# A change to a kernel

A Trainium2 kernel in Tile for eight cores. Each change is traced through the code before it is run; then its result is given, and at the end why.

## The inputs

From the reference program:

~~~python
D_MODEL = 1024
BATCH = 1
SEQ = 1024
DEPTH = 2
N_MIXERS = 2
N_ATTN_LAYERS = (DEPTH + 1) // 2
N_HGRN_LAYERS = DEPTH // 2
ATTN_HEAD_DIM = 64
ATTN_HEADS = D_MODEL // ATTN_HEAD_DIM
DILATED_PATTERNS = ((128, 1), (512, 4), (2048, 16))
N_GROUPS = len(DILATED_PATTERNS)
ROPE_THETA = 10000.0
HGRN_EXPAND = 128
HGRN_HEADS = D_MODEL // HGRN_EXPAND
HGRN_DK = HGRN_EXPAND
HGRN_DV = D_MODEL // HGRN_HEADS
HGRN_CHUNK = 64
D_FF = 4 * D_MODEL
LN_EPS = 1e-5
RMS_EPS = 1e-6
DEEPNORM_ALPHA = (2 * DEPTH) ** 0.25
DEEPNORM_BETA = (8 * DEPTH) ** -0.25
kernel_name = 'hybrid_dilated_attn_hgrn2_deepnorm'
F32 = jnp.float32
_drawn_inputs = setup_float32
def setup_float32(seed: int = 0) -> dict:
    key = jax.random.key(0)
    ks = jax.random.split(key, 13)
    d_attn_in = N_GROUPS * 3 * ATTN_HEADS * ATTN_HEAD_DIM
    d_attn_out = ATTN_HEADS * ATTN_HEAD_DIM
    d_hgrn_in = 2 * HGRN_HEADS * HGRN_DK + HGRN_HEADS * HGRN_DV
    d_hgrn_out = HGRN_HEADS * HGRN_DV
    nrm = lambda k, shape, scale: jax.random.normal(k, shape, F32) * scale
    return {
        'x': nrm(ks[0], (BATCH, SEQ, D_MODEL), 1.0),
        'attn_w_in': nrm(ks[1], (N_ATTN_LAYERS, D_MODEL, d_attn_in), D_MODEL ** -0.5),
        'attn_w_out': nrm(ks[2], (N_ATTN_LAYERS, d_attn_out, D_MODEL), d_attn_out ** -0.5 * DEEPNORM_BETA),
        'hgrn_w_in': nrm(ks[3], (N_HGRN_LAYERS, D_MODEL, d_hgrn_in), D_MODEL ** -0.5),
        'hgrn_w_out': nrm(ks[4], (N_HGRN_LAYERS, d_hgrn_out, D_MODEL), d_hgrn_out ** -0.5 * DEEPNORM_BETA),
        'hgrn_norm_g': 1.0 + nrm(ks[5], (N_HGRN_LAYERS, d_hgrn_out), 0.02),
        'lb_logits': nrm(ks[6], (DEPTH, HGRN_HEADS * HGRN_DK), 0.1),
        'ln_mix_g': 1.0 + nrm(ks[7], (DEPTH, D_MODEL), 0.02),
        'ln_mix_b': nrm(ks[8], (DEPTH, D_MODEL), 0.02),
        'ln_ffn_g': 1.0 + nrm(ks[9], (DEPTH, D_MODEL), 0.02),
        'ln_ffn_b': nrm(ks[10], (DEPTH, D_MODEL), 0.02),
        'ffn_w_up': nrm(ks[11], (DEPTH, D_MODEL, D_FF), D_MODEL ** -0.5),
        'ffn_w_down': nrm(ks[12], (DEPTH, D_FF, D_MODEL), D_FF ** -0.5 * DEEPNORM_BETA),
    }
def setup_float32(seed=0):
    import zlib
    import numpy as np
    out = dict(_drawn_inputs(seed))
    spreads = {}
    factors = {'hgrn_norm_g': 60.239, 'lb_logits': 8.0}
    for name, (base, spread) in spreads.items():
        noise = np.random.default_rng([zlib.crc32(name.encode()), seed]).standard_normal(out[name].shape)
        drawn = base * np.exp(spread * noise) if base else spread * noise
        out[name] = __import__('jax').numpy.asarray(drawn.astype(out[name].dtype))
    for name, factor in factors.items():
        out[name] = (out[name] * factor).astype(out[name].dtype)
    return out
def setup_inputs():
    return {k: jnp.asarray(v).astype(jnp.bfloat16) for k, v in setup_float32(0).items()}
~~~

## The kernel

This version passes the check below. Parts that the changes do not touch are left out, as marked.

~~~python
import math
import ml_dtypes
import numpy as np
import concourse.bass as bass
from concourse import mybir
from concourse.kernels.custom_comms.mesh import (
    tile_mesh_allgather_device,
    tile_mesh_alltoall_device,
)
BF = mybir.dt.bfloat16
F32 = mybir.dt.float32
ACTF = mybir.ActivationFunctionType
ALU = mybir.AluOpType
GROUPS = [list(range(8))]
D = 1024
ALPHA = float(4 ** 0.25)
NEG = -1.0e30
BIG = 3.0e38
RING = 11
def input_shard_spec():
    return {}
def _consts():
# ... lines 23 to 27 left out
    ident = np.eye(128)
# ... lines 29 to 53 left out
def kernel(tc, ins, outs):
# ... lines 55 to 59 left out
    pid = nc.sync.partition_id()
    pe, dve, act, pool_e = nc.tensor, nc.vector, nc.scalar, nc.gpsimd
    from contextlib import ExitStack
    with ExitStack() as es:
        cp = es.enter_context(tc.sbuf_pool(name="const", bufs=1))
        ring = es.enter_context(tc.sbuf_pool(name="ring", bufs=RING))
        pp = es.enter_context(tc.psum_pool(name="ps", bufs=1))
        def ps(shape, dt, tag, bufs, name):
            return pp.tile(shape, dt, tag=tag, bufs=bufs, name=name)
        def ps_pj(shape=(128, 512), dt=F32, name="pj"):
            return ps(list(shape), dt, "pj", 3, name)
        def ps_sc(shape=(128, 512), dt=F32, name="sc"):
            return ps(list(shape), dt, "sc", 2, name)
        ctab = cp.tile([128, cdata.shape[1]], BF, name="ctab")
        def cs(n):
            return ctab[:, offs[n][0] : offs[n][0] + offs[n][1]]
        nc.scalar.dma_start(out=ctab[:, 0:256], in_=cdram[:, 0:256])
        ident, rot, cosT, sinT = cs(0), cs(1), cs(2), cs(3)
        madd, mmin, madd2, mmin2, hmask = cs(4), cs(5), cs(6), cs(7), cs(8)
        xhat = cp.tile([128, 1024], BF, name="xhat")
        xT = cp.tile([128, 8, 128], BF, name="xT")
        actT = cp.tile([128, 8, 128], BF, name="actT")
        small = es.enter_context(tc.sbuf_pool(name="small", bufs=2))
        def load_out_chunks(w):
            res = []
            for h in range(2):
                t = ring.tile([128, 8, 512], BF, tag="w", name="wo")
                nc.sync.dma_start(
                    out=t[:],
                    in_=w[:, h * 512 : (h + 1) * 512].rearrange("(k p) n -> p k n", p=128),
                )
                res.append(t)
            return res
        loads = []
        def after(b, a):
            tc.add_manual_dep(
                b.ins if hasattr(b, "ins") else b, (a.ins if hasattr(a, "ins") else a).name,
                mybir.DependencyInfo(mybir.DependencyClass.Sync, mybir.DependencyReason.DATA),
                reason="order",
            )
        def load_up(w):
            res = []
            for c in range(8):
                t = ring.tile([128, 8, 512], BF, tag="w", name="wu")
                loads.append(nc.sync.dma_start(
                    out=t[:],
                    in_=w[:, c * 512 : (c + 1) * 512].rearrange("(k p) n -> p k n", p=128),
                ))
                res.append(t)
            return res
        def load_down(w):
            res = []
            for h in range(2):
                for c in range(4):
                    t = ring.tile([128, 8, 512], BF, tag="w", name="wd")
                    nc.sync.dma_start(
                        out=t[:],
                        in_=w[c * 1024 : (c + 1) * 1024, h * 512 : (h + 1) * 512].rearrange(
                            "(k p) n -> p k n", p=128
                        ),
                    )
                    res.append(t)
            return res
        def ln_stats(y):
            st = small.tile([128, 2, 6], F32, name="st")
            for h in range(2):
                dve.bn_stats(out=st[:, h, :], in_=y[:, h * 512 : (h + 1) * 512])
            mv = small.tile([128, 2], F32, name="mv")
            dve.bn_aggr(out=mv[:], in_=st[:])
            ve = small.tile([128, 1], F32, name="ve")
            dve.tensor_scalar(out=ve[:], in0=mv[:, 1:2], scalar1=1e-5 / ALPHA ** 2, scalar2=None,
                              op0=ALU.add)
            rs = small.tile([128, 1], F32, name="rs")
            pool_e.tensor_tensor(out=rs[:], in0=ve[:], in1=mhalf[:, 0:1], op=ALU.pow)
            nb = small.tile([128, 1], F32, name="nb")
            dve.scalar_tensor_tensor(
                out=nb[:], in0=mv[:, 0:1], scalar=-1.0, in1=rs[:], op0=ALU.mult, op1=ALU.mult
            )
            return mv, rs, nb
        def ln_to_xT(y, gT, bT):
            mv, rs, nb = ln_stats(y)
            act.activation(
                out=xhat[:, 0:512], in_=y[:, 0:512], func=ACTF.Identity, bias=nb[:], scale=rs[:]
            )
            dve.tensor_scalar(
                out=xhat[:, 512:1024], in0=y[:, 512:1024], scalar1=rs[:], scalar2=nb[:],
                op0=ALU.mult, op1=ALU.add,
            )
            for half in (1, 0):
                pt = (ps_pj if half else ps_sc)((128, 4, 128), BF, "xtp")
                for i in range(4):
                    k = half * 4 + i
                    pe.transpose(out=pt[:, i, :], in_=xhat[:, k * 128 : (k + 1) * 128],
                                 identity=ident)
                for i in range(4):
                    k = half * 4 + i
                    if half:
                        dve.tensor_scalar(
                            out=xT[:, k, :], in0=pt[:, i, :], scalar1=gT[:, k : k + 1],
                            scalar2=bT[:, k : k + 1], op0=ALU.mult, op1=ALU.add,
                        )
                    else:
                        act.activation(
                            out=xT[:, k, :], in_=pt[:, i, :], func=ACTF.Identity,
                            bias=bT[:, k : k + 1], scale=gT[:, k : k + 1],
                        )
        def residual(y, h):
            for k in range(4 * h, 4 * h + 4):
                pe.matmul(out=y[:, k * 128 : (k + 1) * 128], lhsT=xT[:, k, :], rhs=ident,
                          start=(k % 4 == 0), stop=False, skip_group_check=True)
        def out_proj(aT, wch, xrows=None):
            y = ps([128, 1024], F32, "o", 1, "y")
            for h in range(2):
                sl = slice(h * 512, (h + 1) * 512)
                if xrows is not None:
                    pe.matmul(out=y[:, sl], lhsT=ident, rhs=xrows[:, sl], start=True, stop=False,
                              skip_group_check=True)
                else:
                    residual(y, h)
                for k in range(8):
                    pe.matmul(
                        out=y[:, sl], lhsT=aT[:, k, :], rhs=wch[h][:, k, :],
                        start=False, stop=(k == 7), skip_group_check=True,
                    )
            return y
        def ffn(wu, wd):
            for c in range(8):
# ... lines 187 to 193 left out
                r = small.tile([128, 4, 128], BF, name="relu")
                act.activation(out=r[:], in_=hp[:], func=ACTF.Relu)
                dve.scalar_tensor_tensor(
                    out=hT[:, c * 4 : (c + 1) * 4, :], in0=r[:], scalar=1.0 / ALPHA, in1=r[:],
                    op0=ALU.mult, op1=ALU.mult,
                )
            y = ps([128, 1024], F32, "o", 1, "y2")
            for h in range(2):
                residual(y, h)
                for c in range(4):
                    for k in range(8):
                        pe.matmul(
                            out=y[:, h * 512 : (h + 1) * 512], lhsT=hT[:, c * 8 + k, :],
                            rhs=wd[h * 4 + c][:, k, :],
                            start=False, stop=(c == 3 and k == 7), skip_group_check=True,
                        )
            return y
        mhalf = cp.tile([128, 8], F32, name="mhalf")
        dve.memset(mhalf[:], -0.5)
        nla = cp.tile([128, 1], F32, name="nla")
        dve.memset(nla[:], -math.log(ALPHA))
        lnT, lnB = {}, {}
        with ExitStack() as at:
            ap_ = at.enter_context(tc.sbuf_pool(name="attn", bufs=1))
            wk = at.enter_context(tc.sbuf_pool(name="attnwork", bufs=2))
            xaT = ap_.tile([128, 8, 1024], BF, name="xaT")
            Q = [ap_.tile([128, 1024], BF, name=f"Q{g}") for g in range(3)]
            QB = [ap_.tile([128, 1024], BF, name=f"QB{g}") for g in range(3)]
            KA = [ap_.tile([128, 2, 1024], BF, name=f"KA{g}") for g in range(3)]
            mcol = ap_.tile([128, 8, 128], BF, name="mcol")
            mraw = [ap_.tile([128, 8, 2], F32, name=f"mraw{g}") for g in range(3)]
            zero = ap_.tile([128, 128], BF, name="zero")
            wv = ap_.tile([128, 3, 8, 128], BF, name="wv")
            xa_p = at.enter_context(tc.sbuf_pool(name="attnx", bufs=1))
            xr_p = at.enter_context(tc.sbuf_pool(name="attnp", bufs=1))
            wq = xa_p.tile([128, 6, 8, 128], BF, name="wq", offset=0)
            PT = [xa_p.tile([128, 4480], BF, name=f"PT{h}", offset=8960 * h) for h in range(2)]
            xrow = xr_p.tile([128, 8, 1024], BF, name="xrow", offset=0)
            VA = [xr_p.tile([128, 8, 4, 64], BF, name=f"VA{g}", offset=4096 * g) for g in range(3)]
            negM = xr_p.tile([128, 1024], BF, name="negM", offset=12288)
            oT = xr_p.tile([128, 8, 128], BF, name="oT", offset=14336)
            act.preload_act_table_set("natural_log_exp_and_others")
            win = ins["attn_w_in"][0]
            def load_wq(j):
                g, t = j // 3, j % 3
                nc.sync.dma_start(
                    out=wv[:, g, :, :] if t == 2 else wq[:, g * 2 + t, :, :],
                    in_=win[:, bass.ds(pid * 128 + j * 1024, 128)].rearrange(
                        "(k p) n -> p k n", p=128
                    ),
                )
            def load_x(t, q):
                q.dma_start(out=xrow[:, t, :], in_=x_in[0, t * 128 : (t + 1) * 128, :])
            load_x(0, nc.sync)
            load_x(1, nc.scalar)
            load_x(2, nc.sync)
            load_x(3, nc.scalar)
            load_wq(0)
            load_x(4, nc.scalar)
            load_x(5, nc.sync)
            load_wq(1)
            load_x(6, nc.scalar)
# ... lines 256 to 260 left out
            xown = cp.tile([128, 1024], BF, name="xown")
            nc.sync.dma_start(out=xown[:], in_=x_in[0, bass.ds(pid * 128, 128), :])
            for nm in ("ln_mix_g", "ln_mix_b", "ln_ffn_g", "ln_ffn_b"):
                for l in range(2):
                    if nm.startswith("ln_ffn") and l == 1:
                        continue
                    t = cp.tile([128, 8], BF, name=f"T{nm}{l}")
                    nc.sync.dma_start(
                        out=t[:], in_=ins[nm][l].rearrange("(k p) -> p k", p=128),
                        allow_slow_non_contiguous=True,
                    )
                    tf = cp.tile([128, 8], F32, name=f"F{nm}{l}")
                    pool_e.tensor_copy(out=tf[:], in_=t[:])
                    lnT[nm, l] = tf
            gB = cp.tile([128, 1024], BF, name="gB")
            nc.sync.dma_start(out=gB[:], in_=ins["ln_ffn_g"][1].partition_broadcast(128))
            bB = cp.tile([128, 1024], BF, name="bB")
            nc.sync.dma_start(out=bB[:], in_=ins["ln_ffn_b"][1].partition_broadcast(128))
            lbt = cp.tile([128, 2], BF, name="lbt")
            nc.sync.dma_start(
                out=lbt[:],
                in_=ins["lb_logits"][:, bass.ds(pid * 128, 128)].rearrange("l p -> p l"),
                allow_slow_non_contiguous=True,
            )
            ngt = cp.tile([128, 1], BF, name="ngt")
            nc.sync.dma_start(
                out=ngt[:],
                in_=ins["hgrn_norm_g"][:, bass.ds(pid * 128, 128)].rearrange("l p -> p l"),
                allow_slow_non_contiguous=True,
            )
            w_o0 = load_out_chunks(ins["attn_w_out"][0])
            w_u0 = load_up(ins["ffn_w_up"][0])
            w_d0 = load_down(ins["ffn_w_down"][0])
            for g in range(3):
                pool_e.memset(KA[g][64:128, 0, :], 0.0)
                pool_e.memset(KA[g][0:64, 1, :], 0.0)
                if g == 0:
                    pool_e.memset(mcol[:], 0.0)
                    pool_e.memset(zero[:], 0.0)
            for t in range(8):
                pt = (ps_pj if t % 2 == 0 else ps_sc)((128, 8, 128), BF, "xtp")
                for k in range(8):
                    pe.transpose(
# ... lines 304 to 307 left out
                )
            def cols(apx, g, tile, half=None):
                if g == 0:
                    return apx[:, tile * 128 : (tile + 1) * 128]
                if g == 1:
                    r, b = tile % 4, tile // 4
                    return apx.rearrange("p (n r) -> p r n", r=4)[:, r, b * 128 : (b + 1) * 128]
                v = apx.rearrange("p (n r) -> p r n", r=8)[:, tile, :]
                if half is not None:
                    v = v[:, half * 64 : (half + 1) * 64]
                return v
            def keys2(apx, g, tile):
                if g == 0:
                    if tile == 0:
                        return apx[:, 0:128], 128
                    return apx[:, (tile - 1) * 128 : (tile + 1) * 128], 256
                if g == 1:
                    r, b = tile % 4, tile // 4
                    v = apx.rearrange("p (n r) -> p r n", r=4)[:, r, :]
                    if b == 0:
                        return v[:, 0:128], 128
                    return v, 256
                return cols(apx, 2, tile), 128
            def project_qk(g):
                for t2 in range(2):
                    for hf in range(2):
# ... lines 334 to 340 left out
                        qb = wk.tile([128, 512], BF, name="qb")
# ... lines 342 to 344 left out
                        t1 = wk.tile([128, 512], BF, name="t1")
                        dve.tensor_tensor(out=t1[:], in0=rp[:], in1=sinT[:, sl], op=ALU.mult)
                        t3 = wk.tile([128, 512], BF, name="t3")
# ... lines 348 to 357 left out
            def score_max(g):
                for h in range(2):
                    for t0 in range(0, 8, 2):
# ... lines 361 to 368 left out
                        for u in range(2):
# ... lines 370 to 372 left out
                            jk = wk.tile([128, 256], BF, name="junk")
# ... lines 374 to 436 left out
            def qcols(apx, g, t, n):
                if g == 0:
                    return apx[:, t * 128 : t * 128 + n]
                if g == 1:
                    r, b = t % 4, t // 4
                    return apx.rearrange("p (n r) -> p r n", r=4)[:, r, b * 128 : b * 128 + n]
                return cols(apx, 2, t)
# ... lines 444 to 483 left out
            def pv(h):
# ... lines 485 to 491 left out
                def mm(dst, g, t, src):
                    pe.matmul(
                        out=dst,
                        lhsT=VA[g][:, t, 2 * h : 2 * h + 2, :].rearrange("p a e -> p (a e)"),
                        rhs=src, start=False, stop=True, skip_group_check=True,
                    )
# ... lines 498 to 518 left out
                for b in range(2):
                    rec = wk.tile([128, 512], F32, name="rec", bufs=2)
# ... lines 521 to 533 left out
            tile_mesh_alltoall_device(tc, actT[:], oT[:], replica_groups=GROUPS)
        late = es.enter_context(tc.sbuf_pool(name="late", bufs=1, reuse_waits="tile"))
        hT = late.tile([128, 32, 128], BF, name="hT")
        y = out_proj(actT, w_o0, xown)
        ln_to_xT(y, lnT["ln_mix_g", 0], lnT["ln_mix_b", 0])
        y = ffn(w_u0, w_d0)
        def load_cols(w, c0):
            t = ring.tile([128, 8, 512], BF, tag="w", name="wh")
            nc.sync.dma_start(
                out=t[:], in_=w[:, c0 : c0 + 512].rearrange("(k p) n -> p k n", p=128)
            )
            return t
        whi = ins["hgrn_w_in"][0]
        w_f = [load_cols(whi, 1024 + 512 * b) for b in range(2)]
        w_q = [load_cols(whi, 512 * b) for b in range(2)]
        w_i = [load_cols(whi, 2048 + 512 * b) for b in range(2)]
        w_o1 = load_out_chunks(ins["hgrn_w_out"][0])
        ln_to_xT(y, lnT["ln_ffn_g", 0], lnT["ln_ffn_b", 0])
        with ExitStack() as ht:
            hp_ = ht.enter_context(tc.sbuf_pool(name="hgrn", bufs=1, reuse_waits="tile"))
            hk = ht.enter_context(tc.sbuf_pool(name="hgrnwork", bufs=2, reuse_waits="tile"))
            zs = hp_.tile([128, 8, 128], F32, name="zs")
            zr = hp_.tile([128, 8, 128], F32, name="zr")
            qs = hp_.tile([128, 8, 128], BF, name="qs")
            qr = hp_.tile([128, 8, 128], BF, name="qr")
            vs = hp_.tile([128, 8, 128], BF, name="vs")
            vr = hp_.tile([128, 8, 128], BF, name="vr")
            eb = hp_.tile([128, 1024], F32, name="eb")
            kd = hp_.tile([128, 1024], BF, name="kd")
            kT = hp_.tile([128, 8, 128], BF, name="kT")
            q2 = hp_.tile([128, 8, 2, 128], BF, name="q2")
            v2 = hp_.tile([128, 8, 2, 128], BF, name="v2")
            AT = hp_.tile([128, 8, 128], BF, name="AT")
            ohT = hp_.tile([128, 8, 128], BF, name="ohT")
            cm = hp_.tile([128, 512], BF, name="cm")
            hmi = hp_.tile([128, 4, 128], mybir.dt.uint16, name="hmi")
            lb = hp_.tile([128, 1], F32, name="lb")
            oml = hp_.tile([128, 1], F32, name="oml")
            noml = hp_.tile([128, 1], F32, name="noml")
            ng = hp_.tile([128, 1], F32, name="ng")
            pool_e.memset(q2[:], 0.0)
            pool_e.memset(v2[:], 0.0)
            pool_e.memset(AT[:], 0.0)
            pool_e.memset(cm[:], 1.0)
            pool_e.memset(cm[:].rearrange("p (c i) -> p c i", i=64)[:, :, 0:1], 0.0)
            pool_e.tensor_copy(out=hmi[:], in_=hmask.unsqueeze(1).to_broadcast([128, 4, 128]))
            dl = small.tile([128, 1], F32, name="dl")
            dve.tensor_tensor(out=dl[:], in0=lbt[:, 1:2], in1=lbt[:, 0:1], op=ALU.subtract)
            act.activation(out=lb[:], in_=dl[:], func=ACTF.Sigmoid)
            act.activation(out=oml[:], in_=dl[:], func=ACTF.Sigmoid, scale=-1.0)
            dve.tensor_scalar(out=noml[:], in0=oml[:], scalar1=-1.0, scalar2=None, op0=ALU.mult)
            dve.tensor_scalar(out=ng[:], in0=ngt[:], scalar1=1.0 / ALPHA, scalar2=None, op0=ALU.mult)
            for b in range(2):
                p = ps_pj((128, 4, 128), F32, "fps")
                for u in range(4):
                    for k in (4, 5, 6, 7, 0, 1, 2, 3):
                        pe.matmul(out=p[:, u, :], lhsT=w_f[b][:, k, u * 128 : (u + 1) * 128],
                                  rhs=xT[:, k, :], start=(k == 4), stop=(k == 3))
                act.activation(out=zs[:, b * 4 : b * 4 + 4, :], in_=p[:], func=ACTF.Sigmoid)
            tile_mesh_alltoall_device(tc, zr[:], zs[:], replica_groups=GROUPS)
            for b in range(2):
                p = ps_pj((128, 4, 128), F32, "qps")
                for u in range(4):
                    for k in range(8):
                        pe.matmul(out=p[:, u, :], lhsT=w_q[b][:, k, u * 128 : (u + 1) * 128],
                                  rhs=xT[:, k, :], start=(k == 0), stop=(k == 7))
                sq = hk.tile([128, 4, 128], F32, name="sq")
                act.activation(out=sq[:], in_=p[:], func=ACTF.Sigmoid)
                dve.tensor_tensor(out=qs[:, b * 4 : b * 4 + 4, :], in0=p[:], in1=sq[:], op=ALU.mult)
            tile_mesh_alltoall_device(tc, qr[:], qs[:], replica_groups=GROUPS)
            for b in range(2):
                p = ps_pj((128, 4, 128), F32, "vps")
                for k in range(8):
                    pe.matmul(out=p[:].rearrange("p u n -> p (u n)"), lhsT=xT[:, k, :],
                              rhs=w_i[b][:, k, :], start=(k == 0), stop=(k == 7))
                act.copy(out=vs[:, b * 4 : b * 4 + 4, :], in_=p[:])
            tile_mesh_alltoall_device(tc, vr[:], vs[:], replica_groups=GROUPS)
            U, S = {}, {}
            zr2 = zr[:].rearrange("p r n -> p (r n)")
            oo = ps([128, 8, 128], F32, "o", 1, "oo")
            def gates(hf):
                sl = slice(hf * 512, (hf + 1) * 512)
                lf = hk.tile([128, 512], F32, name="lf")
                act.activation(out=lf[:], in_=zr2[:, sl], func=ACTF.Ln, scale=oml[:], bias=lb[:])
                bb = hk.tile([128, 512], F32, name="bb")
                dve.tensor_tensor_scan(out=bb[:], data0=cm[:], data1=lf[:], initial=0.0,
                                       op0=ALU.mult, op1=ALU.add)
                ie = hk.tile([128, 512], F32, name="ie")
                act.activation(out=ie[:], in_=bb[:], func=ACTF.Exp, scale=-1.0)
                act.activation(out=eb[:, sl], in_=bb[:], func=ACTF.Exp)
                dve.scalar_tensor_tensor(out=kd[:, sl], in0=zr2[:, sl], scalar=-1.0, in1=ie[:],
                                         op0=ALU.add, op1=ALU.mult)
            def scale_q(hf):
                sl = slice(hf * 512, (hf + 1) * 512)
                rr = slice(hf * 4, hf * 4 + 4)
                for a in range(2):
                    s64 = slice(64 * a, 64 * a + 64)
                    dve.scalar_tensor_tensor(
                        out=q2[:, rr, a, s64], in0=qr[:, rr, s64], scalar=noml[:],
                        in1=eb[:, sl].rearrange("p (t n) -> p t n", n=128)[:, :, s64],
                        op0=ALU.mult, op1=ALU.mult,
                    )
            def qpair(t):
                return q2[:, t, :, :].rearrange("p a n -> p (a n)").rearrange(
                    "p (b i) -> p b i", i=64
                )[:, 0:4:3, :]
            def keys_T(hf):
                rr = slice(hf * 4, hf * 4 + 4)
                tp = ps_sc((128, 4, 128), BF, "ktp")
                for u in range(4):
                    t = hf * 4 + u
                    pe.transpose(out=tp[:, u, :], in_=kd[:, t * 128 : (t + 1) * 128], identity=ident)
                act.copy(out=kT[:, rr, :], in_=tp[:])
            def intra(hf):
                rr = slice(hf * 4, hf * 4 + 4)
                a = ps_sc((128, 4, 128), F32, "aps")
                for u in range(4):
                    t = hf * 4 + u
                    pe.matmul(out=a[:, u, :].rearrange("p (a i) -> p a i", a=2),
                              lhsT=kd[:, t * 128 : (t + 1) * 128], rhs=qpair(t),
                              start=True, stop=True)
                dve.copy_predicated(out=AT[:, rr, :], mask=hmi[:], data=a[:])
            def states(hf):
                for w in range(2):
                    kvp = ps_pj((128, 2, 2, 128), F32, "kvp")
                    for u in range(2):
                        t = hf * 4 + w * 2 + u
                        pe.matmul(out=kvp[:, u, :, :], lhsT=kT[:, t, :], rhs=v2[:, t, :, :],
                                  start=True, stop=True)
                    for u in range(2):
                        for c2 in range(2):
                            c = 2 * (hf * 4 + w * 2 + u) + c2
                            U[c] = hk.tile([128, 128], F32, name="U", bufs=3)
                            if c == 0:
                                dve.tensor_copy(out=U[c][:], in_=kvp[:, u, c2, :])
                            else:
                                dve.scalar_tensor_tensor(
                                    out=U[c][:], in0=U[c - 1][:], scalar=eb[:, c * 64 - 1 : c * 64],
                                    in1=kvp[:, u, c2, :], op0=ALU.mult, op1=ALU.add,
                                )
                            if c < 15:
                                S[c + 1] = hk.tile([128, 128], BF, name="S", bufs=10)
                                act.activation(out=S[c + 1][:], in_=U[c][:], func=ACTF.Copy,
                                               scale=eb[:, c * 64 + 63 : c * 64 + 64])
            def outputs(hf):
                ss = hk.tile([128, 4], F32, name="ss")
                for u in range(4):
                    t = hf * 4 + u
                    pe.matmul(out=oo[:, t, :], lhsT=AT[:, t, :], rhs=vr[:, t, :], start=True, stop=False)
                    if t > 0:
                        pe.matmul(out=oo[:, t, :], lhsT=q2[:, t, 0, :], rhs=S[2 * t][:],
                                  start=False, stop=False)
                    pe.matmul(out=oo[:, t, :], lhsT=q2[:, t, 1, :], rhs=S[2 * t + 1][:],
                              start=False, stop=True)
                    jq = hk.tile([128, 128], F32, name="jq")
                    act.activation(out=jq[:], in_=oo[:, t, :], func=ACTF.Square,
                                   accum_out=ss[:, u : u + 1])
                se = hk.tile([128, 4], F32, name="se")
                dve.tensor_scalar(out=se[:], in0=ss[:], scalar1=1.0 / 128, scalar2=1e-6,
                                  op0=ALU.mult, op1=ALU.add)
                rs = hk.tile([128, 4], F32, name="rsh")
                pool_e.tensor_tensor(out=rs[:], in0=se[:], in1=mhalf[:, 0:4], op=ALU.pow)
                on = hk.tile([128, 4, 128], BF, name="on")
                dve.tensor_tensor(out=on[:], in0=oo[:, hf * 4 : hf * 4 + 4, :],
                                  in1=rs[:].unsqueeze(2).to_broadcast([128, 4, 128]), op=ALU.mult)
                tp = ps_sc((128, 4, 128), BF, "otp")
                for u in range(4):
                    pe.transpose(out=tp[:, u, :], in_=on[:, u, :], identity=ident)
                act.activation(out=ohT[:, hf * 4 : hf * 4 + 4, :], in_=tp[:], func=ACTF.Copy,
                               scale=ng[:])
            for hf in range(2):
                gates(hf)
            for hf in range(2):
                scale_q(hf)
                keys_T(hf)
                intra(hf)
            v2c = pool_e.tensor_copy(out=v2[0:64, :, 0, :], in_=vr[0:64, :, :])
            loads.clear()
            w_u1 = load_up(ins["ffn_w_up"][1])
            after(loads[0], v2c)
            w_d1 = load_down(ins["ffn_w_down"][1])
            dve.tensor_copy(out=v2[64:128, :, 1, :], in_=vr[64:128, :, :])
            for hf in range(2):
                states(hf)
            for hf in range(2):
                outputs(hf)
            tile_mesh_alltoall_device(tc, actT[:], ohT[:], replica_groups=GROUPS)
        y = out_proj(actT, w_o1)
        ln_to_xT(y, lnT["ln_mix_g", 1], lnT["ln_mix_b", 1])
        y = ffn(w_u1, w_d1)
        mv, rs, nb = ln_stats(y)
        with tc.sbuf_pool(name="fin", bufs=1, reuse_waits="tile") as fp:
            fin = fp.tile([128, 2, 512], BF, name="fin")
            nmu = fp.tile([128, 1], F32, name="nmu")
            dve.tensor_scalar(out=nmu[:], in0=mv[:, 0:1], scalar1=-1.0, scalar2=None, op0=ALU.mult)
            for h in range(2):
                sl = slice(h * 512, (h + 1) * 512)
                t = fp.tile([128, 512], F32, name="ft", bufs=2)
                dve.scalar_tensor_tensor(out=t[:], in0=y[:, sl], scalar=nmu[:], in1=gB[:, sl],
                                         op0=ALU.add, op1=ALU.mult)
                dve.scalar_tensor_tensor(out=fin[:, h, :], in0=t[:], scalar=rs[:], in1=bB[:, sl],
                                         op0=ALU.mult, op1=ALU.add)
                every = fp.tile([128, 8, 512], BF, name=f"every{h}")
                tile_mesh_allgather_device(tc, every[:], fin[:, h, :], "R p f -> S p R f",
# ... lines 738 to 742 left out
~~~

## The check

Each version is built for the chip and then run in the instruction-level simulator with its race detector on. The run must end, and the outputs must be finite and agree with the reference within bounds. A version can fail by a data race, a semaphore race, a deadlock, NaN or inf, wrong values, a read of memory that it has not written, or a refusal by the build. The simulator fills memory that was never written with NaN and refuses most reads of bytes that still belong to an earlier tile. Tile gives a tile its slot at its first write; tiles of one tag take their slots in the order in which the code first writes them, while other ready work may be reordered; a deadlock over slots is found when the kernel is built. The race detector takes semaphore waits and drains, with what follows from them, as order. Queue order serves between TensorE's matmuls and transposes, except in the row-tile case below; on another engine it does not order a compute instruction's write after an earlier compute instruction's read, whatever the distance. It also counts as data races, when nothing orders them, two engines on one PSUM bank and 32-partition quadrant, reads included; two matmuls from different row tiles of one tiling mode into one bank and quadrant; and two Pool instructions in which different Q7 cores both read or both write the same 16 partitions, the cores being counted from each operand's start partition. A wait on an engine's compute instruction covers its earlier compute instructions. Most reads of SBUF or PSUM bytes last written under another tensor's name are refused, padding included.

## Change 1, to the kernel above

~~~diff
--- before.py
+++ after.py
@@ -126,11 +126,9 @@
                 dve.bn_stats(out=st[:, h, :], in_=y[:, h * 512 : (h + 1) * 512])
             mv = small.tile([128, 2], F32, name="mv")
             dve.bn_aggr(out=mv[:], in_=st[:])
-            ve = small.tile([128, 1], F32, name="ve")
-            dve.tensor_scalar(out=ve[:], in0=mv[:, 1:2], scalar1=1e-5 / ALPHA ** 2, scalar2=None,
-                              op0=ALU.add)
             rs = small.tile([128, 1], F32, name="rs")
-            pool_e.tensor_tensor(out=rs[:], in0=ve[:], in1=mhalf[:, 0:1], op=ALU.pow)
+            act.activation(out=rs[:], in_=mv[:, 1:2], func=ACTF.Ln, bias=eln[:])
+            act.activation(out=rs[:], in_=rs[:], func=ACTF.Exp, scale=-0.5)
             nb = small.tile([128, 1], F32, name="nb")
             dve.scalar_tensor_tensor(
                 out=nb[:], in0=mv[:, 0:1], scalar=-1.0, in1=rs[:], op0=ALU.mult, op1=ALU.mult
@@ -208,8 +206,24 @@
                             start=False, stop=(c == 3 and k == 7), skip_group_check=True,
                         )
             return y
-        mhalf = cp.tile([128, 8], F32, name="mhalf")
-        dve.memset(mhalf[:], -0.5)
+        eln = cp.tile([128, 1], F32, name="eln")
+        dve.memset(eln[:], 1e-5 / ALPHA ** 2)
+        erms = cp.tile([128, 1], F32, name="erms")
+        dve.memset(erms[:], 1e-6)
+        lbt = cp.tile([128, 2], BF, name="lbt")
+        nc.sync.dma_start(
+            out=lbt[:],
+            in_=ins["lb_logits"][:, bass.ds(pid * 128, 128)].rearrange("l p -> p l"),
+            allow_slow_non_contiguous=True,
+        )
+        lb = cp.tile([128, 1], F32, name="lb")
+        oml = cp.tile([128, 1], F32, name="oml")
+        noml = cp.tile([128, 1], F32, name="noml")
+        dl = small.tile([128, 1], F32, name="dl")
+        dve.tensor_tensor(out=dl[:], in0=lbt[:, 1:2], in1=lbt[:, 0:1], op=ALU.subtract)
+        act.activation(out=lb[:], in_=dl[:], func=ACTF.Sigmoid)
+        sg = act.activation(out=oml[:], in_=dl[:], func=ACTF.Sigmoid, scale=-1.0)
+        dve.tensor_scalar(out=noml[:], in0=oml[:], scalar1=-1.0, scalar2=None, op0=ALU.mult)
         nla = cp.tile([128, 1], F32, name="nla")
         dve.memset(nla[:], -math.log(ALPHA))
         lnT, lnB = {}, {}
@@ -232,7 +246,7 @@
             VA = [xr_p.tile([128, 8, 4, 64], BF, name=f"VA{g}", offset=4096 * g) for g in range(3)]
             negM = xr_p.tile([128, 1024], BF, name="negM", offset=12288)
             oT = xr_p.tile([128, 8, 128], BF, name="oT", offset=14336)
-            act.preload_act_table_set("natural_log_exp_and_others")
+            after(act.preload_act_table_set("natural_log_exp_and_others"), sg)
             win = ins["attn_w_in"][0]
             def load_wq(j):
                 g, t = j // 3, j % 3
@@ -276,12 +290,6 @@
             nc.sync.dma_start(out=gB[:], in_=ins["ln_ffn_g"][1].partition_broadcast(128))
             bB = cp.tile([128, 1024], BF, name="bB")
             nc.sync.dma_start(out=bB[:], in_=ins["ln_ffn_b"][1].partition_broadcast(128))
-            lbt = cp.tile([128, 2], BF, name="lbt")
-            nc.sync.dma_start(
-                out=lbt[:],
-                in_=ins["lb_logits"][:, bass.ds(pid * 128, 128)].rearrange("l p -> p l"),
-                allow_slow_non_contiguous=True,
-            )
             ngt = cp.tile([128, 1], BF, name="ngt")
             nc.sync.dma_start(
                 out=ngt[:],
@@ -560,61 +568,60 @@
             vr = hp_.tile([128, 8, 128], BF, name="vr")
             eb = hp_.tile([128, 1024], F32, name="eb")
             kd = hp_.tile([128, 1024], BF, name="kd")
+            kl = hp_.tile([128, 1024], BF, name="kl")
             kT = hp_.tile([128, 8, 128], BF, name="kT")
-            q2 = hp_.tile([128, 8, 2, 128], BF, name="q2")
-            v2 = hp_.tile([128, 8, 2, 128], BF, name="v2")
-            AT = hp_.tile([128, 8, 128], BF, name="AT")
+            qd = hp_.tile([128, 1024], BF, name="qd")
+            AT = hp_.tile([128, 8, 64], BF, name="AT")
+            SS = hp_.tile([128, 128, 16], BF, name="SS")
+            decb = hp_.tile([128, 32, 16], F32, name="decb")
             ohT = hp_.tile([128, 8, 128], BF, name="ohT")
             cm = hp_.tile([128, 512], BF, name="cm")
-            hmi = hp_.tile([128, 4, 128], mybir.dt.uint16, name="hmi")
-            lb = hp_.tile([128, 1], F32, name="lb")
-            oml = hp_.tile([128, 1], F32, name="oml")
-            noml = hp_.tile([128, 1], F32, name="noml")
+            hmi = hp_.tile([128, 4, 64], mybir.dt.uint16, name="hmi")
             ng = hp_.tile([128, 1], F32, name="ng")
-            pool_e.memset(q2[:], 0.0)
-            pool_e.memset(v2[:], 0.0)
             pool_e.memset(AT[:], 0.0)
+            pool_e.memset(decb[:, :, 0:1], 0.0)
             pool_e.memset(cm[:], 1.0)
             pool_e.memset(cm[:].rearrange("p (c i) -> p c i", i=64)[:, :, 0:1], 0.0)
-            pool_e.tensor_copy(out=hmi[:], in_=hmask.unsqueeze(1).to_broadcast([128, 4, 128]))
-            dl = small.tile([128, 1], F32, name="dl")
-            dve.tensor_tensor(out=dl[:], in0=lbt[:, 1:2], in1=lbt[:, 0:1], op=ALU.subtract)
-            act.activation(out=lb[:], in_=dl[:], func=ACTF.Sigmoid)
-            act.activation(out=oml[:], in_=dl[:], func=ACTF.Sigmoid, scale=-1.0)
-            dve.tensor_scalar(out=noml[:], in0=oml[:], scalar1=-1.0, scalar2=None, op0=ALU.mult)
+            for a in range(2):
+                s64 = slice(64 * a, 64 * a + 64)
+                pool_e.tensor_copy(out=hmi[s64, :, :],
+                                   in_=hmask[s64, s64].unsqueeze(1).to_broadcast([64, 4, 64]))
             dve.tensor_scalar(out=ng[:], in0=ngt[:], scalar1=1.0 / ALPHA, scalar2=None, op0=ALU.mult)
-            for b in range(2):
-                p = ps_pj((128, 4, 128), F32, "fps")
+            def features(w, b, name):
+                p = ps_pj((128, 4, 128), F32, name)
                 for u in range(4):
                     for k in (4, 5, 6, 7, 0, 1, 2, 3):
-                        pe.matmul(out=p[:, u, :], lhsT=w_f[b][:, k, u * 128 : (u + 1) * 128],
+                        pe.matmul(out=p[:, u, :], lhsT=w[:, k, u * 128 : (u + 1) * 128],
                                   rhs=xT[:, k, :], start=(k == 4), stop=(k == 3))
-                act.activation(out=zs[:, b * 4 : b * 4 + 4, :], in_=p[:], func=ACTF.Sigmoid)
-            tile_mesh_alltoall_device(tc, zr[:], zs[:], replica_groups=GROUPS)
+                return p
             for b in range(2):
-                p = ps_pj((128, 4, 128), F32, "qps")
-                for u in range(4):
-                    for k in range(8):
-                        pe.matmul(out=p[:, u, :], lhsT=w_q[b][:, k, u * 128 : (u + 1) * 128],
-                                  rhs=xT[:, k, :], start=(k == 0), stop=(k == 7))
+                p = features(w_q[b], b, "qps")
                 sq = hk.tile([128, 4, 128], F32, name="sq")
                 act.activation(out=sq[:], in_=p[:], func=ACTF.Sigmoid)
                 dve.tensor_tensor(out=qs[:, b * 4 : b * 4 + 4, :], in0=p[:], in1=sq[:], op=ALU.mult)
             tile_mesh_alltoall_device(tc, qr[:], qs[:], replica_groups=GROUPS)
             for b in range(2):
-                p = ps_pj((128, 4, 128), F32, "vps")
+                p = features(w_f[b], b, "fps")
+                sg = act.activation(out=zs[:, b * 4 : b * 4 + 4, :], in_=p[:], func=ACTF.Sigmoid)
+            tile_mesh_alltoall_device(tc, zr[:], zs[:], replica_groups=GROUPS)
+            tl = act.preload_act_table_set("natural_log_exp_and_others")
+            after(tl, sg)
+            for b in range(2):
+                p = ps_pj((128, 512), F32, "vps")
                 for k in range(8):
-                    pe.matmul(out=p[:].rearrange("p u n -> p (u n)"), lhsT=xT[:, k, :],
-                              rhs=w_i[b][:, k, :], start=(k == 0), stop=(k == 7))
-                act.copy(out=vs[:, b * 4 : b * 4 + 4, :], in_=p[:])
+                    pe.matmul(out=p[:], lhsT=xT[:, k, :], rhs=w_i[b][:, k, :],
+                              start=(k == 0), stop=(k == 7))
+                dve.tensor_copy(out=vs[:, b * 4 : b * 4 + 4, :].rearrange("p u n -> p (u n)"), in_=p[:])
             tile_mesh_alltoall_device(tc, vr[:], vs[:], replica_groups=GROUPS)
-            U, S = {}, {}
             zr2 = zr[:].rearrange("p r n -> p (r n)")
+            qr2 = qr[:].rearrange("p r n -> p (r n)")
             oo = ps([128, 8, 128], F32, "o", 1, "oo")
             def gates(hf):
                 sl = slice(hf * 512, (hf + 1) * 512)
                 lf = hk.tile([128, 512], F32, name="lf")
-                act.activation(out=lf[:], in_=zr2[:, sl], func=ACTF.Ln, scale=oml[:], bias=lb[:])
+                g0 = act.activation(out=lf[:], in_=zr2[:, sl], func=ACTF.Ln, scale=oml[:], bias=lb[:])
+                if hf == 0:
+                    after(g0, tl)
                 bb = hk.tile([128, 512], F32, name="bb")
                 dve.tensor_tensor_scan(out=bb[:], data0=cm[:], data1=lf[:], initial=0.0,
                                        op0=ALU.mult, op1=ALU.add)
@@ -623,76 +630,40 @@
                 act.activation(out=eb[:, sl], in_=bb[:], func=ACTF.Exp)
                 dve.scalar_tensor_tensor(out=kd[:, sl], in0=zr2[:, sl], scalar=-1.0, in1=ie[:],
                                          op0=ALU.add, op1=ALU.mult)
-            def scale_q(hf):
-                sl = slice(hf * 512, (hf + 1) * 512)
-                rr = slice(hf * 4, hf * 4 + 4)
-                for a in range(2):
-                    s64 = slice(64 * a, 64 * a + 64)
-                    dve.scalar_tensor_tensor(
-                        out=q2[:, rr, a, s64], in0=qr[:, rr, s64], scalar=noml[:],
-                        in1=eb[:, sl].rearrange("p (t n) -> p t n", n=128)[:, :, s64],
-                        op0=ALU.mult, op1=ALU.mult,
-                    )
-            def qpair(t):
-                return q2[:, t, :, :].rearrange("p a n -> p (a n)").rearrange(
-                    "p (b i) -> p b i", i=64
-                )[:, 0:4:3, :]
+                ends = eb[:, sl].rearrange("p (c i) -> p c i", i=64)[:, :, 63:64]
+                dve.tensor_tensor(
+                    out=kl[:, sl].rearrange("p (c i) -> p c i", i=64),
+                    in0=kd[:, sl].rearrange("p (c i) -> p c i", i=64),
+                    in1=ends.to_broadcast([128, 8, 64]), op=ALU.mult,
+                )
+                dve.scalar_tensor_tensor(out=qd[:, sl], in0=qr2[:, sl], scalar=noml[:],
+                                         in1=eb[:, sl], op0=ALU.mult, op1=ALU.mult)
             def keys_T(hf):
                 rr = slice(hf * 4, hf * 4 + 4)
                 tp = ps_sc((128, 4, 128), BF, "ktp")
                 for u in range(4):
                     t = hf * 4 + u
-                    pe.transpose(out=tp[:, u, :], in_=kd[:, t * 128 : (t + 1) * 128], identity=ident)
+                    pe.transpose(out=tp[:, u, :], in_=kl[:, t * 128 : (t + 1) * 128], identity=ident)
                 act.copy(out=kT[:, rr, :], in_=tp[:])
             def intra(hf):
                 rr = slice(hf * 4, hf * 4 + 4)
-                a = ps_sc((128, 4, 128), F32, "aps")
+                a_ = ps_sc((128, 4, 64), F32, "aps")
                 for u in range(4):
-                    t = hf * 4 + u
-                    pe.matmul(out=a[:, u, :].rearrange("p (a i) -> p a i", a=2),
-                              lhsT=kd[:, t * 128 : (t + 1) * 128], rhs=qpair(t),
-                              start=True, stop=True)
-                dve.copy_predicated(out=AT[:, rr, :], mask=hmi[:], data=a[:])
-            def states(hf):
-                for w in range(2):
-                    kvp = ps_pj((128, 2, 2, 128), F32, "kvp")
-                    for u in range(2):
-                        t = hf * 4 + w * 2 + u
-                        pe.matmul(out=kvp[:, u, :, :], lhsT=kT[:, t, :], rhs=v2[:, t, :, :],
+                    for a in range(2):
+                        c = (hf * 4 + u) * 2 + a
+                        sl = slice(c * 64, c * 64 + 64)
+                        pe.matmul(out=a_[64 * a : 64 * a + 64, u, :], lhsT=kd[:, sl], rhs=qd[:, sl],
                                   start=True, stop=True)
-                    for u in range(2):
-                        for c2 in range(2):
-                            c = 2 * (hf * 4 + w * 2 + u) + c2
-                            U[c] = hk.tile([128, 128], F32, name="U", bufs=3)
-                            if c == 0:
-                                dve.tensor_copy(out=U[c][:], in_=kvp[:, u, c2, :])
-                            else:
-                                dve.scalar_tensor_tensor(
-                                    out=U[c][:], in0=U[c - 1][:], scalar=eb[:, c * 64 - 1 : c * 64],
-                                    in1=kvp[:, u, c2, :], op0=ALU.mult, op1=ALU.add,
-                                )
-                            if c < 15:
-                                S[c + 1] = hk.tile([128, 128], BF, name="S", bufs=10)
-                                act.activation(out=S[c + 1][:], in_=U[c][:], func=ACTF.Copy,
-                                               scale=eb[:, c * 64 + 63 : c * 64 + 64])
+                dve.copy_predicated(out=AT[:, rr, :], mask=hmi[:], data=a_[:])
             def outputs(hf):
                 ss = hk.tile([128, 4], F32, name="ss")
                 for u in range(4):
-                    t = hf * 4 + u
-                    pe.matmul(out=oo[:, t, :], lhsT=AT[:, t, :], rhs=vr[:, t, :], start=True, stop=False)
-                    if t > 0:
-                        pe.matmul(out=oo[:, t, :], lhsT=q2[:, t, 0, :], rhs=S[2 * t][:],
-                                  start=False, stop=False)
-                    pe.matmul(out=oo[:, t, :], lhsT=q2[:, t, 1, :], rhs=S[2 * t + 1][:],
-                              start=False, stop=True)
                     jq = hk.tile([128, 128], F32, name="jq")
-                    act.activation(out=jq[:], in_=oo[:, t, :], func=ACTF.Square,
+                    act.activation(out=jq[:], in_=oo[:, hf * 4 + u, :], func=ACTF.Square,
                                    accum_out=ss[:, u : u + 1])
-                se = hk.tile([128, 4], F32, name="se")
-                dve.tensor_scalar(out=se[:], in0=ss[:], scalar1=1.0 / 128, scalar2=1e-6,
-                                  op0=ALU.mult, op1=ALU.add)
                 rs = hk.tile([128, 4], F32, name="rsh")
-                pool_e.tensor_tensor(out=rs[:], in0=se[:], in1=mhalf[:, 0:4], op=ALU.pow)
+                act.activation(out=rs[:], in_=ss[:], func=ACTF.Ln, scale=1.0 / 128, bias=erms[:])
+                act.activation(out=rs[:], in_=rs[:], func=ACTF.Exp, scale=-0.5)
                 on = hk.tile([128, 4, 128], BF, name="on")
                 dve.tensor_tensor(out=on[:], in0=oo[:, hf * 4 : hf * 4 + 4, :],
                                   in1=rs[:].unsqueeze(2).to_broadcast([128, 4, 128]), op=ALU.mult)
@@ -703,20 +674,50 @@
                                scale=ng[:])
             for hf in range(2):
                 gates(hf)
+            ends = eb[:].rearrange("p (c i) -> p c i", i=64)[:, 1:16, 63]
+            dve.tensor_copy(out=decb[:, :, 1:16],
+                            in_=ends.unsqueeze(1).to_broadcast([128, 32, 15]))
             for hf in range(2):
-                scale_q(hf)
                 keys_T(hf)
                 intra(hf)
-            v2c = pool_e.tensor_copy(out=v2[0:64, :, 0, :], in_=vr[0:64, :, :])
+            kvs = [ps_pj((128, 32, 16), F32, "kv") for _ in range(3)]
+            kvs.append(ps([128, 32, 16], F32, "v", 1, "kv3"))
+            first = None
+            for e4 in range(4):
+                es_ = slice(e4 * 32, e4 * 32 + 32)
+                for t in range(8):
+                    for a in range(2):
+                        s64 = slice(64 * a, 64 * a + 64)
+                        m = pe.matmul(out=kvs[e4][:, :, 2 * t + a], lhsT=kT[s64, t, :],
+                                      rhs=vr[s64, t, es_], start=True, stop=True)
+                        first = first or m
+                dve.tensor_tensor_scan(
+                    out=SS[:, es_, :].rearrange("p e c -> p (e c)"),
+                    data0=decb[:].rearrange("p e c -> p (e c)"),
+                    data1=kvs[e4][:].rearrange("p e c -> p (e c)"),
+                    initial=0.0, op0=ALU.mult, op1=ALU.add,
+                )
+            for t in range(8):
+                for a in range(2):
+                    s64 = slice(64 * a, 64 * a + 64)
+                    pe.matmul(out=oo[s64, t, :], lhsT=AT[s64, t, :], rhs=vr[s64, t, :],
+                              start=True, stop=True, skip_group_check=True)
+            for hf in range(2):
+                for e2 in range(2):
+                    es_ = slice(e2 * 64, e2 * 64 + 64)
+                    for t in range(hf * 4, hf * 4 + 4):
+                        for a in range(2):
+                            c = 2 * t + a
+                            if c == 0:
+                                continue
+                            pe.matmul(out=oo[64 * a : 64 * a + 64, t, es_],
+                                      lhsT=qd[:, c * 64 : c * 64 + 64], rhs=SS[:, es_, c - 1],
+                                      start=False, stop=True, skip_group_check=True)
+                outputs(hf)
             loads.clear()
             w_u1 = load_up(ins["ffn_w_up"][1])
-            after(loads[0], v2c)
             w_d1 = load_down(ins["ffn_w_down"][1])
-            dve.tensor_copy(out=v2[64:128, :, 1, :], in_=vr[64:128, :, :])
-            for hf in range(2):
-                states(hf)
-            for hf in range(2):
-                outputs(hf)
+            after(loads[0], first)
             tile_mesh_alltoall_device(tc, actT[:], ohT[:], replica_groups=GROUPS)
         y = out_proj(actT, w_o1)
         ln_to_xT(y, lnT["ln_mix_g", 1], lnT["ln_mix_b", 1])
~~~

### Trace

1. The diff, hunk by hunk.
 - `ln_stats`: `ve` and the Pool `pow` go; two ScalarE activations (Ln with bias `eln`, Exp with scale -0.5) write `rs`.
 - Constants: `mhalf` goes; `eln`, `erms` come; `lbt`, `lb`, `oml`, `noml`, `dl` are made early.
 - The early table preload gets an edge from `sg`; the later `lbt` load goes.
 - HGRN tiles: `q2` and `v2` go; `kl`, `qd`, `SS`, `decb` come; `AT` and `hmi` shrink to 64 columns.
 - Projections: q before f, a preload `tl` after the sigmoids, a VectorE copy for v.
 - `gates`: an edge from `tl`, plus `kl` and `qd`.
 - `keys_T` transposes `kl`; `intra` writes 64-row halves of one bank; `states` goes; `outputs` keeps only the norm.
 - Main body: `decb` copy, four `kvs` banks (tags "pj" three times, "v" once), scans, matmuls into `oo`, `load_up` with an edge from `first`.

2. `ln_stats`. rs = exp(-0.5·ln(var + 1e-5/ALPHA²)), the same function as the old power. `eln` is a [128,1] F32 tile that `dve.memset(eln[:], 1e-5 / ALPHA ** 2)` writes before the first call. The second activation reads and writes `rs` in place; it is a tracked read-after-write on one tile, and Tile generates the wait. Nothing is lost here.

3. Early lower bound. `lbt` is loaded whole by the moved DMA, under its own name, before `dl` reads both columns. `lb`, `oml` and `noml` are filled in `cp`, a pool that lives to the end. `after(act.preload_act_table_set(...), sg)` points from an earlier instruction to a later one; `after` is defined higher up. No cycle. Whether `mhalf` has a user in left-out lines cannot be settled.

4. `decb` and the scan arithmetic. `decb[:, :, 0:1]` is zeroed by Pool and `decb[:, :, 1:16]` is copied from `eb` at columns 64·c+63 for c = 1..15. So all 16 columns are written. The flattened scan over (e, c) meets a factor of 0 at c = 0, which restarts the state for every e. For c = 1 it computes end_1·S_0 + kv_1, and kv uses `kl` = kd·end, so the state is already scaled to its chunk end. `SS[:, es_, c - 1]` against `qd` of chunk c is the right pairing; for c = 15 it reads column 14. Signs: `kd` carries (z-1) and `noml` carries -(1-lb); the product is right, once each.

5. `intra`. For hf=0, u=0: a=0 writes `a_[0:64, 0, :]` with K=128, M=64; a=1 writes `a_[64:128, 0, :]`. All matmuls use all 128 rows, so there is one row tile and two column tiles in different quadrants. Each is a closed single matmul, and later clears of bits leave data alone. The mask uses `hmask[s64, s64]`, the two diagonal blocks, written to all 128 partitions of `hmi`. `AT` is zeroed first by Pool. This part holds.

6. The `kvs` matmuls. A [128, 32, 16] F32 tile is 512·4 = 2048 bytes, one bank. The write is
`pe.matmul(out=kvs[e4][:, :, 2 * t + a], lhsT=kT[s64, t, :], rhs=vr[s64, t, es_], start=True, stop=True)`.
For e4=0, t=0, a=0: operands on partitions 0-63, K=64, M=128, output all four quadrants, columns 0, 16, ... For a=1: operands on partitions 64-127, the same four quadrants of the same bank, columns 1, 17, ... Which tile does each use? The Trainium skill's TensorE page takes the row position from where `lhsT` and `rhs` start in SBUF: 0 and 64. These are two row tiles of one 64-row mode. Does something order them? Both are on TensorE, both depend only on `kT` and `vr`, they touch disjoint columns, and no DMA or engine stands between them.
The skill's PSUM page says different row tiles may not access one bank at the same time and that software must synchronise them; a collision arises in one bank and quadrant even at disjoint columns. Tile gives two TensorE instructions queue order only, which does not suffice across row tiles. Middle trip t=4: columns 8 and 9, the same bank. Last trip e4=3, t=7, a=1 follows a=0 in the "v" bank alike. The old `states` avoided this by zero-padding `v2` and contracting over 128 rows. So the pair is unordered, on every trip. This is a fault.

7. The intra products into `oo`. a=0 uses row tile 0 and writes `oo[0:64]`; a=1 uses row tile 64 and writes `oo[64:128]`. Different quadrants, so the row-tile question does not bite between them. The following inter matmuls have K=128 and are a different tiling mode.

8. Written bits in `oo`. It is 8·128·4 = 4096 bytes, two banks; t = 0..3 lie in the first. The loop issues `start=True` for t = 0, 1, 2, 3 on partitions 0-63 before any inter matmul. Each start clears the bits of the entire bank over its quadrants. After t=3 only columns 384-511 have set bits. Then for hf=0, e2=0, t=1, a=0 (c=2), `start=False` meets clear bits in columns 128-191 and overwrites the intra result instead of adding. Only t=3 and t=7 add; for c=0 no inter matmul comes and the data stays. Thus most output rows would lose their intra-chunk part: finite, but well off. A second fault, after the first in program order.

9. The remaining places. `outputs(0)` reads bank one while hf=1 writes bank two; different banks. `erms` is written before use. In-place `rs` is as in step 2. The ring holds 11 slots: `w_o1` takes 2, `w_u1` takes 8, one is left for `w_d1`, and the rest follow the second FFN's reads. `after(loads[0], first)` waits for a matmul that needs only `kT`, `vr` and PSUM slots; no cycle is seen. The "pj" slots for three `kv` tiles come free after `vps` is copied. Whether "v" already has a bank lies in left-out lines: "pj" 3, "sc" 2 and "o" 2 make 7 banks, so one more fits.

10. Weighing. Step 6 is certain on any schedule, since the two row tiles alternate back to back into one bank and nothing orders them. Step 8 is certain too but shows only in values compared later. The race is met first, with the first pair of `kvs` matmuls. The forecast is a data race in PSUM across row tiles, with wrong values behind it.

Verdict before the run: it fails with a data race (chance of passing: 3 in 100).

### Result

The version failed with a data race.

~~~text
concourse.bass_interp.WorkerRaceCondition: Worker process crashed during simulation: 1 (exit code 1), 2 (exit code 1), 4 (exit code 1)
Worker 1 raised bass_rust.PsumBankConflict: PSUM bank conflict (core 0): PE WRITE(kv_1937) and the earlier PE WRITE(kv_1937) both use PSUM bank 0, partitions 0-31, and nothing orders them: the earlier instruction is PE instruction #2202 and engine PE is only synchronized with PE instructions through #2176. PSUM collision: two Tensor Engine matmuls from different row tiles (stationary operands at SBUF partitions 0 and 64, tiling mode 64x128) write the same PSUM bank quadrant (partitions 0-127 and 0-127) without ordering. The PE array runs different row tiles of one tiling mode concurrently; on  [cut]
Prior Instruction I-1941 :  PE Matmult wait:S[DMAHOSTGEN3_88]>=32 out=[dt.float32@kv_1937_set:[[512, 128], [16, 32]]] in=[dt.bfloat16@vr_1684_set:[[1024, 64], [1, 32]], dt.bfloat16@kT_1688_set:[[1024, 64], [1, 128]]] start_tensor_calc=True stop_tensor_calc=True tile_size=(64, 128) tile_position=(0, 0) ldweights=False  update:S[PE_88]++1 layer=timed_kernel
Current Instruction I-1942 :  PE Matmult out=[dt.float32@kv_1937_set+1:[[512, 128], [16, 32]]] in=[dt.bfloat16@vr_1684_set+65536:[[1024, 64], [1, 32]], dt.bfloat16@kT_1688_set+65536:[[1024, 64], [1, 128]]] start_tensor_calc=True stop_tensor_calc=True tile_size=(64, 128) tile_position=(64, 0) ldweights=False  layer=timed_kernel
Prior Instruction Traceback:
File "kernel.py", line 691, in kernel
m = pe.matmul(out=kvs[e4][:, :, 2 * t + a], lhsT=kT[s64, t, :],
Current Instruction Traceback:
File "kernel.py", line 691, in kernel
m = p
~~~

## Trying a fix

Step 6 found it: I-1941 and I-1942 are the pair `a=0`, `a=1` into kv_1937, bank 0, row tiles 0 and 64 of mode 64x128. Zero-padding `kT` per half gives every product all 128 rows. The overwrite in `oo`, step 8, is mended alike by one start per bank.

~~~diff
--- before.py
+++ after.py
@@ -570,5 +570,5 @@
             kd = hp_.tile([128, 1024], BF, name="kd")
             kl = hp_.tile([128, 1024], BF, name="kl")
-            kT = hp_.tile([128, 8, 128], BF, name="kT")
+            kT = hp_.tile([128, 8, 2, 128], BF, name="kT")
             qd = hp_.tile([128, 1024], BF, name="qd")
             AT = hp_.tile([128, 8, 64], BF, name="AT")
@@ -579,4 +579,5 @@
             hmi = hp_.tile([128, 4, 64], mybir.dt.uint16, name="hmi")
             ng = hp_.tile([128, 1], F32, name="ng")
+            pool_e.memset(kT[:], 0.0)
             pool_e.memset(AT[:], 0.0)
             pool_e.memset(decb[:, :, 0:1], 0.0)
@@ -645,5 +646,7 @@
                     t = hf * 4 + u
                     pe.transpose(out=tp[:, u, :], in_=kl[:, t * 128 : (t + 1) * 128], identity=ident)
-                act.copy(out=kT[:, rr, :], in_=tp[:])
+                for a in range(2):
+                    s64 = slice(64 * a, 64 * a + 64)
+                    act.copy(out=kT[s64, rr, a, :], in_=tp[s64, :, :])
             def intra(hf):
                 rr = slice(hf * 4, hf * 4 + 4)
@@ -688,7 +691,6 @@
                 for t in range(8):
                     for a in range(2):
-                        s64 = slice(64 * a, 64 * a + 64)
-                        m = pe.matmul(out=kvs[e4][:, :, 2 * t + a], lhsT=kT[s64, t, :],
-                                      rhs=vr[s64, t, es_], start=True, stop=True)
+                        m = pe.matmul(out=kvs[e4][:, :, 2 * t + a], lhsT=kT[:, t, a, :],
+                                      rhs=vr[:, t, es_], start=True, stop=True)
                         first = first or m
                 dve.tensor_tensor_scan(
@@ -702,5 +704,5 @@
                     s64 = slice(64 * a, 64 * a + 64)
                     pe.matmul(out=oo[s64, t, :], lhsT=AT[s64, t, :], rhs=vr[s64, t, :],
-                              start=True, stop=True, skip_group_check=True)
+                              start=(t % 4 == 0), stop=True, skip_group_check=True)
             for hf in range(2):
                 for e2 in range(2):
~~~

All `kvs` products now share one row tile, and the zero half of `kT` drops the other chunk. In `oo`, starts at t = 0 and 4 clear each bank once per half, so later products overwrite clear columns and inter products add, as `residual` does. `kT` grows by 2048 bytes per partition, less than the removed `U` and `S` buffers held. Remaining risks are a fault hidden behind the race and the new numerics of the scan. Chance of passing: 80 in 100.

The patched version passed the check.

The pass confirms that the race is gone and the values are within bounds; no run tested the `oo` hunk alone, and the patched version was not run on a chip. It cures the fault and gives up the 64-row contraction of the `kvs` products. "one start per bank" is wrong: each `oo` bank gets two, one for each `a`, in different quadrants.

## Why change 1 failed

The deciding rule, from the Trainium skill's PSUM page: different row tiles of one tiling mode may not write one bank and quadrant at once, and queue order does not separate them. The original `states` was protected by zero-padded `v2`, which kept every contraction at 128 rows. A chip would be harmed: the page measures error 1004 at four or more fp32 columns, and each matmul here writes 32. This kernel on a chip: not run.

The trace in hindsight. The forecast of the failure was right. Step 6 decided it, down to the pair: columns 0 and 1 of the first bank, partitions 0 and 64.

One slip, in step 9: after one slot is left for `w_d1`, "the rest follow the second FFN's reads". Of the remaining 7 tiles, 2 can take the slots of `w_o1`, which `out_proj` reads before that FFN; 5 must follow the reads of `w_u1`.

Step 8's second fault was not reached by the failing run. By the PSUM page it is sound, and the patched version lacks it: only t = 0 and t = 4 start, so a later intra product meets clear bits, overwrites and sets them, and the inter products add. No run shows that fault by itself.

Steps 3 and 9 left `mhalf` and tag "v" to unseen lines; the patched version builds without `mhalf` and with the "v" bank, which settles both. Step 7's quadrant argument also held there.

To carry over. When zero-padded operands give way to partition-sliced ones, read each matmul's operand start partitions as row tiles, and check whether two different row tiles of one tiling mode write one PSUM bank and quadrant with only queue order between.
